# A change to a kernel

A Trainium2 kernel in raw Bass. Each change is traced through the code before it is run; then its result is given, and at the end why.

## The inputs

From the reference program:

~~~python
D_MODEL = 1024
BATCH = 1
SEQ = 512
DEPTH = 1
DEC_BATCH = 8
DEC_SEQ = 1
PAST_LEN = 1024
PAGE_SIZE = 128
MIX_WIDTH = D_MODEL
RWKV_WIDTH = MIX_WIDTH // 2
RWKV_HEAD = 64
RWKV_HEADS = RWKV_WIDTH // RWKV_HEAD
W_LORA = 64
A_LORA = 64
G_LORA = 128
RWKV_COLS = 3 * RWKV_WIDTH + W_LORA + A_LORA + G_LORA
SWA_WIDTH = MIX_WIDTH - RWKV_WIDTH
SWA_HEAD = 64
SWA_HEADS = SWA_WIDTH // SWA_HEAD
SWA_KV_HEADS = 2
KV_WIDTH = SWA_KV_HEADS * SWA_HEAD
SWA_COLS = SWA_WIDTH + 2 * KV_WIDTH
IN_COLS = RWKV_COLS + SWA_COLS
WINDOW = 128
BLOCK = 128
ROPE_THETA = 10000.0
MEM_TOKENS = 256
X_HEADS = 4
X_HEAD = 128
X_WIDTH = X_HEADS * X_HEAD
N_GROUPS = 4
EXPERTS_PER_GROUP = 8
TOP_K = 2
EXPERT_HIDDEN = 128
NORM_EPS = 1e-5
GN_EPS = 64e-5
L2_EPS = 1e-12
kernel_name = 'hymba_rwkv7_swa_sink_hmoe_step'
F32 = jnp.float32
~~~

The reference program's inputs, by name, type and shape:

~~~text
x_prompt: float32 [1, 512, 1024]
x_sample: float32 [8, 1, 1024]
mem_prompt: float32 [1, 256, 1024]
state_rwkv_shift: float32 [1, 8, 1792]
state_rwkv_wkv: float32 [1, 8, 8, 64, 64]
cache_swa_k: float32 [1, 8, 128, 2, 64]
cache_swa_v: float32 [1, 8, 128, 2, 64]
cache_mem_k: float32 [1, 8, 256, 4, 128]
cache_mem_v: float32 [1, 8, 256, 4, 128]
norm_mix: float32 [1, 1024]
w_in: float32 [1, 1024, 2560]
mu_shift: float32 [1, 1792]
w_decay0: float32 [1, 512]
w_decay_up: float32 [1, 64, 512]
a0: float32 [1, 512]
w_a_up: float32 [1, 64, 512]
w_g_up: float32 [1, 128, 512]
k_k: float32 [1, 512]
k_a: float32 [1, 512]
r_k: float32 [1, 8, 64]
ln_x_w: float32 [1, 512]
ln_x_b: float32 [1, 512]
attn_sink: float32 [1, 8]
w_out: float32 [1, 1024, 1024]
norm_cross: float32 [1, 1024]
norm_mem: float32 [1, 1024]
w_cq: float32 [1, 1024, 512]
w_ck: float32 [1, 1024, 512]
w_cv: float32 [1, 1024, 512]
w_co: float32 [1, 512, 1024]
norm_ffn: float32 [1, 1024]
w_group_router: float32 [1, 1024, 4]
b_group_router: float32 [1, 4]
w_expert_router: float32 [1, 1024, 32]
b_expert_router: float32 [1, 32]
w_exp_gate: float32 [1, 4, 8, 1024, 128]
w_exp_up: float32 [1, 4, 8, 1024, 128]
w_exp_down: float32 [1, 4, 8, 128, 1024]
norm_final: float32 [1024]
~~~

## The kernel

This version passes the check below. Parts that the changes do not touch are left out, as marked.

~~~python
from contextlib import ExitStack
import numpy as np
import concourse.bass as bass
from concourse import mybir
F32 = mybir.dt.float32
I32 = mybir.dt.int32
U32 = mybir.dt.uint32
ALU = mybir.AluOpType
ACT = mybir.ActivationFunctionType
X = mybir.AxisListType.X
P = 128
D = 1024
KD = D // P
SEQ = 512
NS = 8
NT = SEQ + NS
HALF = NT // 2
TILES = SEQ // P
# ... lines 19 to 23 left out
RW = 14
# ... lines 25 to 31 left out
KAPPA = float(np.exp(-0.5))
NEG = -1e30
NE = 32
FH = 128
PAIRS_E = 2 * NT
BS = 64
# ... lines 38 to 44 stand in the diff
FRONT_ORDER = [("proj", 12), ("proj", 13), ("proj", 14), ("lora_in", 0), ("proj", 15), ("mT", 0), ("lora", 0), ("mem", 0),
               ("proj", 4), ("proj", 5), ("proj", 6), ("proj", 7), ("proj", 0), ("pre", 0), ("proj", 1), ("pre", 1),
               ("sums", 0), ("post", 0), ("proj", 2), ("sums", 1), ("pre", 2), ("post", 1), ("proj", 3), ("proj", 8),
               ("sums", 2), ("pre", 3), ("post", 2), ("proj", 9), ("proj", 10), ("sums", 3), ("post", 3),
               ("proj", 11), ("proj", 16), ("proj", 17), ("proj", 18), ("proj", 19)]
RECUR_ORDER = [("tok", 0, 0), ("AB", 0, 0), ("AB", 0, 1), ("N0", 0, 0), ("level", 0, 0), ("level", 0, 1),
               ("sample", 0, 0)] + [("level", 0, k) for k in range(2, 6)] + [("fin", 0, 0)]
for _t in range(1, TILES):
    RECUR_ORDER += [("tok", _t, 0), ("U", _t - 1, 0)] + [("sample", 0, 1)] * (_t == 1) + \
# ... lines 54 to 67 left out
def tile_rows(t):
    return P if t < TILES else NS
def bank_plan():
# ... lines 71 to 87 left out
    for what, t, n in RECUR_ORDER:
# ... lines 89 to 96 left out
        else:
            g += {"tok": [(("tok", t, i), "a") for i in range(3)],
# ... lines 99 to 107 left out
                  "vk": [(("vtok",), "a"), (("kvout",), "a")],
# ... lines 109 to 135 left out
def small_kernel(nc, A, O):
    plan = bank_plan()
    place = {key: n for n, (key, _) in enumerate(plan)}
    rank, count = {}, {"v": 0, "a": 0}
    for key, e in plan:
        count[e] += 1
        rank[key] = (e, count[e])
# ... lines 143 to 149 stand in the diff
                start = at["_end"]
                at["_end"] = start + words
            at[name] = start
            return arena[:, start:start + words]
        at["_end"] = 0
# ... lines 155 to 158 left out
        tri = region("tri", P)
        sel = region("sel", 5 * P).rearrange("p (a t) -> p a t", a=5)
        cosT = region("cosT", NT)
        sinT = region("sinT", NT)
        misc = region("misc", MISC)
# ... lines 164 to 174 left out
        shiftS = region("shiftS", RW * NS).rearrange("p (j n) -> p j n", j=RW)
        PC = region("PC", 32).rearrange("p (c n) -> p c n", c=4)
        wS = region("wS", 32).rearrange("p (c n) -> p c n", c=4)
        hA = region("hA", KD * NT).rearrange("p (k n) -> p k n", k=KD)
        hB = region("hB", KD * NT).rearrange("p (k n) -> p k n", k=KD)
        ring = [region(f"ring{i}", 4096) for i in range(3)]
        PR = region("PR", RW * (NT + 1)).rearrange("p (j n) -> p j n", j=RW)
        SQ = region("SQ", SW * NT).rearrange("p (j n) -> p j n", j=SW)
        B0 = region("B0", 4 * NT).rearrange("p (c n) -> p c n", c=4)
        B1 = region("B1", 4 * NT).rearrange("p (c n) -> p c n", c=4)
        xreg = region("x", 5 * D)
        x = xreg.rearrange("p (t n) -> p t n", t=5)
# ... lines 187 to 193 stand in the diff
        junk = arena[:, at["B0"]:at["B0"] + D]
        prow = arena[:, at["B0"] + 1100:at["B0"] + 1100 + P]
        srow = arena[:, at["B1"]:at["B1"] + RCOLS]
        sg = arena[:, at["x"]:at["x"] + 2080].rearrange("p (c n) -> p c n", c=4)
        aa = arena[:, at["x"] + 2080:at["x"] + 4160].rearrange("p (c n) -> p c n", c=4)
        reset = arena[:, at["x"] + 4160:at["x"] + 4160 + SEQ]
        tmp = [arena[:, at["x"] + 4672 + i * NT:at["x"] + 4672 + (i + 1) * NT] for i in range(9)]
        assert at["x"] + 4672 + 9 * NT <= at["_end"] and at["tokV"] == at["x"] + 5 * D
# ... lines 202 to 204 left out
        Xi = arena[:, at["x"]:at["x"] + 1024].rearrange("p (h t) -> p h t", h=H)
        Mi = [arena[:, at["x"] + 1024 * (1 + i):at["x"] + 1024 * (2 + i)].rearrange("p (h t) -> p h t", h=H)
              for i in range(2)]
        Ni = [arena[:, at["x"] + 1024 * (3 + i):at["x"] + 1024 * (4 + i)].rearrange("p (h t) -> p h t", h=H)
# ... lines 209 to 217 left out
        SS = arena[:, at["hB"] + 2080:at["hB"] + 2080 + 2048].rearrange("p (i j) -> p i j", i=32)
# ... lines 219 to 223 left out
        svt6 = ring[0][0:NS, 0:3072].rearrange("p (a n) -> p a n", a=6)
        ysr = ring[1][0:NS, 512:1024]
        shiftO = arena[0:9, at["tokV"]:at["tokV"] + RCOLS]
        wkvO = ring[1][0:64, 0:512]
        RK = [hA.rearrange("p k n -> p (k n)")[:, i * NT:(i + 1) * NT] for i in range(2)]
        hAf = arena[:, at["hA"]:at["hA"] + KD * NT]
        vtok = hAf[:, 1040:1552].rearrange("p (t n) -> p t n", t=4)
        PTa = hAf[:, 1552:3600].rearrange("p (h a q) -> p h a q", h=H, a=2)
        PTc = arena[:, at["tokV"]:at["tokV"] + 1024].rearrange("p (h a q) -> p h a q", h=XH, a=2)
        kvO = hAf[:, 3600:3984]
        Sm = [ring[2][:, 2048 * i:2048 * (i + 1)] for i in range(2)]
        ropeT = lora[:, 0:HALF]
        SmW = [arena[:, at[f"B{1 - i}"]:at[f"B{1 - i}"] + 2048] for i in range(2)]
        ysq = ring[2][:, 0:4 * NT].rearrange("p (c n) -> p c n", c=4)
        ydev = B0
        Kc = arena[:, at["tokV"]:at["tokV"] + 1024].rearrange("p (b n) -> p b n", b=NS)
        Vc = arena[:, at["tokV"] + 1024:at["tokV"] + 2048].rearrange("p (b n) -> p b n", b=NS)
        kTs = STr[:, 0:1024].rearrange("p (b s) -> p b s", b=NS)
        QD = STr[:, 1024:1088].rearrange("p (b c e) -> p b c e", b=NS, c=4)
        sT = STr[:, 2048:2048 + 64]
        pTs = STr[:, 2112:2112 + 64]
        xn = [arena[:, at["PR"] + i * D:at["PR"] + (i + 1) * D] for i in range(2)]
        kv_ring = [arena[:, at["PR"] + (2 + i) * 1024:at["PR"] + (3 + i) * 1024].rearrange("p (a n) -> p a n", a=2)
# ... lines 247 to 249 left out
            return kv_ring[b] if b < 4 else late[b - 4]
        KT = [arena[:, at["B1"] + i * 1024:at["B1"] + (i + 1) * 1024].rearrange("p (h a s) -> p h a s", h=XH, a=2)
              for i in range(2)]
# ... lines 253 to 261 stand in the diff
        NW = len(wslots)
        we = [arena[:, w:w + 3072].rearrange("p (a n) -> p a n", a=3) for w in wslots]
        xg = [arena[:, at["hA"] + i * D:at["hA"] + (i + 1) * D] for i in range(NB3)]
        yb = [arena[0:BS, at["B0"] + i * D:at["B0"] + (i + 1) * D] for i in range(NB3)]
        xTe = [arena[:, at["PR"] + 6 * D + i * KD * BS:at["PR"] + 6 * D + (i + 1) * KD * BS]
               .rearrange("p (k n) -> p k n", k=KD) for i in range(2)]
        silu, act_f = [arena[:, at["maskAB"] + i * P:at["maskAB"] + (i + 1) * P] for i in range(2)]
        silu, act_e = silu[0:BS], act_f[0:BS]
        actT = arena[:, at["maskAB"] + 2 * P:at["maskAB"] + 2 * P + BS]
        gfin = arena[:, at["tokV"] + 1024:at["tokV"] + 2048]
        wr = STr[:, 256:256 + KD * 36].rearrange("p (k n) -> p k n", k=KD)
        rbias = STr[:, 544:580]
        ydt = [arena[:, at["ring0"] + i * 2048:at["ring0"] + (i + 1) * 2048].rearrange("p (j n) -> p j n", j=2)
               for i in range(5)]
        hBf = arena[:, at["hB"]:at["hB"] + KD * NT]
        off = [0]
        def route_region(n, dt=None):
            v = hBf[:, off[0]:off[0] + n]
            off[0] += n
            return v if dt is None else v.bitcast(dt)
        T5 = TILES + 1
        Lg = route_region(T5 * 36).rearrange("p (t n) -> p t n", t=T5)
        Le = route_region(T5 * NE).rearrange("p (t n) -> p t n", t=T5)
        Ta = route_region(T5 * NE).rearrange("p (t n) -> p t n", t=T5)
        oh = [route_region(T5 * NE).rearrange("p (t n) -> p t n", t=T5) for _ in range(2)]
        ohg = route_region(T5 * 4).rearrange("p (t n) -> p t n", t=T5)
        Mk = route_region(T5 * NE).rearrange("p (t n) -> p t n", t=T5)
        RC = route_region(6 * NE)
# ... lines 290 to 304 stand in the diff
        ids = [route_region(1, I32)[0:BS] for _ in range(NB3)]
        onesm = route_region(P)
        scrap = route_region(5)
        assert off[0] <= KD * NT
# ... lines 309 to 315 stand in the diff
        evac = {"v": sem("emptied_by_vector"), "a": sem("emptied_by_scalar")}
        s_const = sem("constants_loaded")
        s_par = sem("params_loaded")
# ... lines 319 to 353 left out
        s_cache = sem("window_rows_loaded")
        s_newkv = sem("new_window_rows_written")
# ... lines 356 to 363 left out
        s_rope = sem("keys_rotated")
        s_rw = sem("router_weights_loaded")
        s_hn = [sem(f"normed_rows_written{i}") for i in range(2)]
# ... lines 367 to 377 stand in the diff
        s_wd = [sem(f"down_loaded{i}") for i in range(NW)]
        s_osc = sem("beyond_rows_scattered")
        s_free = sem("beyond_block_may_start")
# ... lines 381 to 402 left out
        s_kvw = sem("prompt_window_rows_written")
# ... lines 404 to 415 left out
        def done(eng, key):
            e, k = rank[key]
            eng.wait_ge(evac[e], k)
# ... lines 419 to 425 left out
        block = ctx.enter_context(nc.Block())
        w_in = A["w_in"][0].rearrange("(p k) n -> p k n", k=KD)
        loads = []
        for i, grp in enumerate((3, "w_ck", "w_cv", 1, 0, 2, 4)):
# ... lines 430 to 440 left out
        for key, s, _, _ in loads:
# ... lines 442 to 451 left out
        def _(sp):
# ... lines 453 to 461 left out
            sp.dma_start(srow[0:NS, :], A["state_rwkv_shift"][0]).then_inc(s_par, 16)
            for i, name in enumerate(("norm_mix", "norm_mem", "norm_cross", "norm_ffn")):
# ... lines 464 to 466 left out
            sp.dma_start(x[0:NS, 4, :], A["x_sample"][:, 0, :]).then_inc(s_x[4], 16)
            for i in range(3):
                key, s, src, k = loads[i]
                sp.dma_start(weights(key, k), src).then_inc(s_w[s], 16)
                if i == 0:
                    sp.dma_start(arena[:, P:at["gains"]], c[:, P:at["gains"]]).then_inc(s_const, 16)
                    sp.dma_start(memX, A["mem_prompt"][0].rearrange("(t p) n -> p t n", p=P)).then_inc(s_mem, 16)
                    sp.dma_start(lora[0:64, :], A["w_decay_up"][0]).then_inc(s_const, 16)
                    sp.dma_start(lora[64:128, :], A["w_a_up"][0]).then_inc(s_const, 16)
                    sp.dma_start(gup, A["w_g_up"][0]).then_inc(s_const, 16)
            row = A["attn_sink"]
            sp.dma_start(sinks[:, 0:H], bass.AP(row.tensor, row.offset, [[0, P], [1, H]])).then_inc(s_sink, 16)
            sp.dma_start(sinks[0:64, H:H + 1], bass.AP(row.tensor, row.offset, [[0, NS], [1, H], [1, 1]])) \
# ... lines 480 to 486 left out
            sp.dma_start(O["prompt_mem_k"][0, 0].rearrange("(t p) h d -> p t (h d)", p=P), mkS).then_inc(s_mout, 16)
            done(sp, ("mv", 1))
            sp.dma_start(O["prompt_mem_v"][0, 0].rearrange("(t p) h d -> p t (h d)", p=P), mv).then_inc(s_mout, 16)
            done(sp, ("shift_out", 3))
            sp.dma_start(O["prompt_shift"][0], shiftO[0:1, :]).then_inc(s_shout, 16)
            sp.dma_start(O["sample_shift"][0], shiftO[1:9, :]).then_inc(s_shout, 16)
            for kv in "kv":
                sp.dma_start(O[f"sample_swa_{kv}"][0, :, 0:P - 1], A[f"cache_swa_{kv}"][0, :, 1:P]) \
# ... lines 495 to 502 left out
            for a in range(5):
                src = vec_d[a].rearrange("b (h j) -> (b h) j", j=HD)
                src = bass.AP(src.tensor, src.offset, [[HD, NS * H], [0, 2], [1, HD]])
# ... lines 506 to 508 left out
            sp.dma_start(O["sample_wkv"][0].rearrange("b h (u i) j -> (b h u) (i j)", u=2),
# ... lines 510 to 513 left out
            sp.wait_ge(full, place[("Y", 2)] + 1)
            sp.dma_start(ysr, ys_d).then_inc(s_ysl, 16)
            sp.wait_ge(full, place[("WT", 3)] + 1)
# ... lines 517 to 525 stand in the diff
            done(sp, ("ysT",))
            for i in range(n_early, n_early + 2):
                key, s, src, k = loads[i]
# ... lines 529 to 545 stand in the diff
            sp.wait_ge(s_fin, 1)
            for b in range(4):
                memory_load("k", b, kv_ring[b], s_kvr[b])
# ... lines 549 to 553 left out
            for b in range(4, NS):
                if b == 6:
                    for m in range(4, NS):
# ... lines 557 to 565 left out
            sp.dma_start(rbias[:, 0:4], bass.AP(b1.tensor, b1.offset, [[0, P], [1, 4]])).then_inc(s_rw, 16)
            sp.dma_start(rbias[:, 4:36], bass.AP(b2.tensor, b2.offset, [[0, P], [1, NE]])).then_inc(s_rw, 16)
            sp.dma_start(gfin, bass.AP(b3.tensor, b3.offset, [[0, P], [1, D]])).then_inc(s_rw, 16)
# ... lines 569 to 571 left out
            def load_expert(i, e, gu, dn):
                sp.dma_start(we[i][:, 0, :], wge[bass.ds(e, 1)].rearrange("a p n -> (a p) n")).then_inc(gu, 16)
                sp.dma_start(we[i][:, 1, :], wue[bass.ds(e, 1)].rearrange("a p n -> (a p) n")).then_inc(gu, 16)
                sp.dma_start(we[i][:, 2, :], wde[bass.ds(e, 1)].rearrange("a p n -> (a p) n")).then_inc(dn, 16)
            for t in range(T5):
# ... lines 577 to 584 stand in the diff
            sp.wait_ge(s_hn[0], 48)
            sp.wait_ge(s_hn[1], 32)
# ... lines 587 to 594 stand in the diff
                    sp.wait_ge(s_eid, 1)
                    load_expert(i, it * NW + i, s_wgu[i], s_wd[i])
            for i in range(NB3):
# ... lines 598 to 600 left out
            with sp.If(beyond > 0):
                with sp.Fori(0, OVER) as n:
                    sp.wait_ge(s_free, n + 1)
                    sp.wait_ge(s_eid, 1)
                    e = sp.value_load(eidI[0:1, bass.ds(n, 1)], min_val=0, max_val=NE - 1)
# ... lines 606 to 610 left out
            for t in range(T5):
                R = tile_rows(t)
                sp.dma_start(ydt[t][0:R, :, :], prow_d[t * P:t * P + R]).then_inc(s_yl[t], 16)
            for t in range(T5):
                R = tile_rows(t)
                sp.wait_ge(s_res, t + 1)
                dst = O["y_prompt"][0, t * P:(t + 1) * P, :] if t < TILES else O["y_sample"][:, 0, :]
                sp.dma_start(dst, x[0:R, t, :]).then_inc(s_out, 16)
            sp.wait_ge(s_out, 16 * (2 + T5))
        @block.gpsimd
        def _(pool):
# ... lines 622 to 624 left out
            for n in range(NCH):
                cols = slice(n * CH, (n + 1) * CH)
                inv = small[:, 8:40].rearrange("p (c n) -> p c n", c=4)[:, :, n:n + 1].to_broadcast([P, 4, CH])
# ... lines 628 to 631 left out
            def link(ins):
                chained[0] += 1
                ins.then_inc(s_pch, 1)
                pool.wait_ge(s_pch, chained[0])
            tt = pool.tensor_tensor
            pool.wait_ge(s_svl, 16 * 7)
            a_, b_, k_, w_, r_ = [sv[:, i, :].unsqueeze(1).to_broadcast([P, 32, HD]) for i in range(5)]
            tt(Stmp, SS, a_, ALU.mult).then_inc(s_sa, 1)
            link(tt(SS, SS, w_, ALU.mult))
            pool.wait_ge(s_ssa, 1)
            link(tt(Stmp, b_, ssa.unsqueeze(2).to_broadcast([P, 32, HD]), ALU.mult))
# ... lines 643 to 656 stand in the diff
            def wait(sem, value):
                pool.wait_ge(sem, value)
                pool.wait_ge(s_idx, 1)
# ... lines 660 to 665 left out
            def gather(i, b):
                pool.tensor_copy(idg[i], tokI[0:BS, bass.ds(b, 1)]).then_inc(s_idc, 1)
            def scatter_index(i, b):
                pool.tensor_copy(ids[i], pidI[0:BS, bass.ds(b, 1)]).then_inc(s_idc, 1)
            def start_gather(i, signal=None):
                pool.indirect_dma_start(xg[i][0:BS], None, hn_d, bass.IndirectOffsetOnAxis(idg[i].bitcast(U32), 0),
                                        bounds_check=NT - 1, oob_is_err=False).then_inc(signal or s_gx[i], 16)
            def start_scatter(i):
                pool.indirect_dma_start(pair_d, bass.IndirectOffsetOnAxis(ids[i].bitcast(U32), 0), yb[i], None,
                                        bounds_check=PAIRS_E - 1, oob_is_err=False).then_inc(s_ys[i], 16)
# ... lines 676 to 702 left out
            with pool.If(beyond > 0):
                pool.memset(scrap, 0.0).then_inc(s_free, 1)
                with pool.Fori(0, OVER) as n:
                    wait(s_free, n + 1)
                    pool.tensor_copy(idg[0], tokI[0:BS, bass.ds(n + NE, 1)]).then_inc(s_idc, 1)
                    pool.tensor_copy(ids[0], pidI[0:BS, bass.ds(n + NE, 1)]).then_inc(s_idc, 1)
# ... lines 709 to 712 left out
                    pool.indirect_dma_start(pair_d, bass.IndirectOffsetOnAxis(ids[0].bitcast(U32), 0), yb[0], None,
                                            bounds_check=PAIRS_E - 1, oob_is_err=False).then_inc(s_osc, 16)
# ... lines 715 to 718 left out
        def _(pe):
            last = [None]
            def mm(out, lhsT, rhs, start=True, stop=True):
                last[0] = pe.matmul(out, lhsT, rhs, start=start, stop=stop, skip_group_check=True)
            def tr(out, in_):
                n = in_.shape[0]
                last[0] = pe.transpose(out, in_, ident[0:n, 0:n])
# ... lines 726 to 764 left out
            def lora_products():
                pe.wait_ge(s_const, 64)
# ... lines 767 to 1027 left out
            pe.wait_ge(s_cache, 64)
# ... lines 1029 to 1102 left out
            def prompt_values(t):
# ... lines 1104 to 1113 left out
                for h in range(XH):
                    for a in range(2):
                        mm(o[:, h * P:(h + 1) * P], mv[:, a, h * P:(h + 1) * P], PTc[:, h, a, :], a == 0, a == 1)
                close()
            def keys_T(b):
                pe.wait_ge(s_kvr[b % 4], 16 * (b // 4 + 1))
                for st in range(2):
                    o = reuse(pe, ("ckT", b, st))
                    for h in range(XH):
                        tr(o[:, h * P:(h + 1) * P], kv_ring[b % 4][:, st, h * P:(h + 1) * P])
                    close()
            def sample_scores(b):
                done(pe, ("ckT", b, 1))
                o = reuse(pe, ("cs", b))
                for st in range(2):
                    for h in range(XH):
                        mm(o[:, 4 * st + h:4 * st + h + 1], KT[b % 2][:, h, st, :], qT[:, h, SEQ + b:SEQ + b + 1])
# ... lines 1131 to 1135 left out
            for st in range(2):
                tr(o[0:32, st * P:(st + 1) * P], csS[:, st, :])
# ... lines 1138 to 1140 left out
            for st in range(2):
                tr(o[:, st * 32:(st + 1) * 32], Sm[1][0:32, st * P:(st + 1) * P])
# ... lines 1143 to 1145 left out
            for b in range(NS):
# ... lines 1147 to 1150 left out
                for h in range(XH):
                    for st in range(2):
                        mm(o[:, 4 * b + h:4 * b + h + 1], values_of(b)[:, st, h * P:(h + 1) * P],
# ... lines 1154 to 1158 left out
            for t in range(TILES + 1):
                R = tile_rows(t)
                for n in range(2):
                    o = reuse(pe, ("wc", t, n))
                    for h in range(XH):
                        mm(o[0:R, :], yT[:, h, t * P:t * P + R], weights(("w_co",), 4)[:, h, n * 512:(n + 1) * 512],
# ... lines 1165 to 1169 left out
            for t in range(T5):
                R = tile_rows(t)
                o = reuse(pe, ("route", t))
                for k in range(KD):
                    mm(o[0:R, 0:36], hA[:, k, t * P:t * P + R], wr[:, k, :], k == 0, k == KD - 1)
# ... lines 1175 to 1188 stand in the diff
            bY = [banks[4], banks[5]]
            def rows_T(i, b, r):
                pe.wait_ge(s_gx[i % NB3], r * 32 + (i // NB3 * 16 + 16))
# ... lines 1192 to 1258 left out
        def _(act):
            chain = [0]
            def link(ins):
                chain[0] += 1
                ins.then_inc(a_ch, 1)
                act.wait_ge(a_ch, chain[0])
# ... lines 1265 to 1280 left out
            def projected(key, o):
                _, j, s = key
                dst = PR[:, j, 1 + s * HALF:1 + (s + 1) * HALF] if j < RW else SQ[:, j - RW, s * HALF:(s + 1) * HALF]
                return act.copy(dst, o[:, 0:HALF])
            def lora_sigmoid(key, o):
                name, c, s = key
                dst, bias = (sg, "w_decay0") if name == "lora_w" else (aa, "a0")
# ... lines 1288 to 1294 left out
            for what, n in FRONT_ORDER:
                if what == "proj":
                    from_psum([("proj", n, s) for s in range(2)], projected)
                elif what == "lora_in":
                    act.wait_ge(s_mix, 2)
                    link(act.activation(PR[0:64, 12, 1:1 + NT], PR[0:64, 12, 1:1 + NT], ACT.Tanh))
                    act.activation(PR[:, 13, 1:1 + NT], PR[:, 13, 1:1 + NT], ACT.Sigmoid).then_inc(s_act, 1)
# ... lines 1302 to 1321 left out
            for i in range(6):
                o = filled(act, ("svec", i))
                act.copy(svt6[:, i, :], o[0:NS, :]).then_inc(evac["a"], 1)
# ... lines 1325 to 1339 left out
            for what, t, n in RECUR_ORDER:
                if what == "vk":
                    o = filled(act, ("vtok",))
                    act.copy(vtok, o[:, :].rearrange("p (t n) -> p t n", t=4)).then_inc(evac["a"], 1)
                    o = filled(act, ("kvout",))
                    link(act.copy(kvO[:, 0:P], o[:, 0:P]))
                    act.copy(kvO[0:NS, P:3 * P], o[0:NS, P:3 * P]).then_inc(evac["a"], 1)
# ... lines 1347 to 1428 left out
            act.activation(Ta[:, :, 0:4], Ta[:, :, 0:4], ACT.Exp).then_inc(s_exp2, 1)
# ... lines 1430 to 1465 left out
        def _(dve):
            chain = [0]
            def link(ins):
                chain[0] += 1
                ins.then_inc(v_ch, 1)
                dve.wait_ge(v_ch, chain[0])
            tt, ts, stt = dve.tensor_tensor, dve.tensor_scalar, dve.scalar_tensor_tensor
# ... lines 1473 to 1478 left out
            dve.tensor_copy(shiftS, o[:, 0:RW * NS].rearrange("p (j n) -> p j n", j=RW)).then_inc(evac["v"], 1)
            def first_rows(t):
# ... lines 1481 to 1485 left out
                ts(rows, rows, ms, None, ALU.mult).then_inc(s_xn, 1)
# ... lines 1487 to 1521 left out
            def before_sums(c, mixed):
# ... lines 1523 to 1530 left out
                stt(B1[:, c, :], R_, pcol("r_k", c), K_, ALU.mult, ALU.mult).then_inc(s_rk, 1)
# ... lines 1532 to 1577 left out
            def softmax(n, rows, heads, W, sink):
# ... lines 1579 to 1585 left out
                ts(neg, mx, -1.0, None, ALU.mult).then_inc(s_max, 1)
            def normalise(n, rows, heads, W, sink):
# ... lines 1588 to 1594 left out
                tt(sm, sm, sums.unsqueeze(2).to_broadcast([rows, heads, W]), ALU.mult).then_inc(s_prob, 1)
# ... lines 1596 to 1606 left out
            for what, t, n in RECUR_ORDER:
                hs = slice(n * HALF, (n + 1) * HALF)
                if what == "sample" and n == 0:
                    dve.wait_ge(s_sa, 1)
                    dve.tensor_reduce(ssa, Stmp, X, ALU.add).then_inc(s_ssa, 1)
                elif what == "sample":
                    dve.wait_ge(s_ss, 1)
                    link(tt(Stmp, SS, sv[:, 4, :].unsqueeze(1).to_broadcast([P, 32, HD]), ALU.mult))
                    dve.tensor_reduce(sy, Stmp, X, ALU.add).then_inc(s_ss, 1)
# ... lines 1616 to 1665 left out
                elif what == "fin":
                    for key, dst in (("akv", akv), ("G", Gt)):
                        o = filled(dve, (key, t))
                        dve.tensor_copy(dst, o[:, :]).then_inc(evac["v"], 1)
# ... lines 1670 to 1709 left out
            for g in range(2):
                o = filled(dve, ("ss", g))
                dve.tensor_copy(sT.rearrange("p (b g m) -> p b g m", b=NS, g=2)[:, :, g, :],
                                o[:, 0:32].rearrange("p (b m) -> p b m", b=NS)).then_inc(evac["v"], 1)
            o = filled(dve, ("ssT",))
            ts(SmW[0][0:64, 0:P], o[0:64, 0:P], HD ** -0.5, None, ALU.mult).then_inc(evac["v"], 1)
# ... lines 1716 to 1731 left out
            def residual(key, first, gi, hkey):
# ... lines 1733 to 1740 left out
                for t in range(TILES + 1):
# ... lines 1742 to 1749 left out
                    ts(xn[t % 2][0:R, :], x[0:R, t, :], ms, None, ALU.mult).then_inc(s_xn2, 1)
# ... lines 1751 to 1753 left out
            def gained(hkey, t, gi):
                R = tile_rows(t)
                for i in range(2):
                    o = filled(dve, (hkey, t, i))
                    g = gains[:, gi, 4 * i:4 * i + 4].unsqueeze(2).to_broadcast([P, 4, R])
                    tt(hA[:, 4 * i:4 * i + 4, t * P:t * P + R],
                       o[:, :].rearrange("p (k n) -> p k n", k=4)[:, :, 0:R], g, ALU.mult).then_inc(evac["v"], 1)
            dve.wait_ge(s_kvw, 32)
            residual("wo", 0, 2, "xT2")
            for what, n in CROSS_ORDER:
                if what == "xs":
                    sm = Sm[(5 + n) % 2][:, 0:1024].rearrange("p (h s) -> p h s", h=XH)
                    for i in range(2):
                        o = filled(dve, ("xs", n, i))
                        ts(sm[:, 2 * i:2 * i + 2, :], o[:, :].rearrange("p (n s) -> p n s", n=2), P ** -0.5, None,
# ... lines 1769 to 1780 left out
            ts(Sm[1][0:32, 0:MT], o[0:32, 0:MT], P ** -0.5, None, ALU.mult).then_inc(evac["v"], 1)
# ... lines 1782 to 1786 left out
            o = filled(dve, ("co",))
            dve.tensor_copy(yT[:, 0:4, SEQ:NT], o[:, 0:4 * NS].rearrange("p (b h) -> p h b", h=XH)) \
                .then_inc(evac["v"], 1)
# ... lines 1790 to 1798 stand in the diff
                tt(Lg[0:R, t, :], o[0:R, 0:36], rbias[0:R, :], ALU.add).then_inc(evac["v"], 1)
            done(dve, ("route", 4))
            def wide(a, n):
                return a.unsqueeze(2).to_broadcast([P, T5, n])
            def first_max(src, n, top, out):
                io = iota[:, 0:n].unsqueeze(1).to_broadcast([P, T5, n])
                link(dve.tensor_reduce(top, src, X, ALU.max))
                link(tt(out, src, wide(top, n), ALU.is_lt))
                link(stt(out, out, 100.0, io, ALU.mult, ALU.add))
                link(dve.tensor_reduce(mi, out, X, ALU.min))
                link(tt(out, io, wide(mi, n), ALU.is_equal))
            lg, le = Lg[:, :, 0:4], Lg[:, :, 4:36]
            first_max(lg, 4, gmx, ohg)
            tt(Ta[:, :, 0:4], lg, wide(gmx, 4), ALU.subtract).then_inc(s_exp1, 1)
            dve.wait_ge(s_exp2, 1)
            link(dve.tensor_reduce(psel, Ta[:, :, 0:4], X, ALU.add))
            link(dve.reciprocal(psel, psel))
            link(ts(ohg, ohg, -NEG, NEG, ALU.mult, ALU.add))
            for t in range(T5):
                tt(Le[:, t, :].rearrange("p (g e) -> p g e", g=4), le[:, t, :].rearrange("p (g e) -> p g e", g=4),
                   ohg[:, t, :].unsqueeze(2).to_broadcast([P, 4, 8]), ALU.add)
            link(dve.memset(small[:, 44:45], 0.0))
            first_max(Le, NE, m1, oh[0])
            link(stt(Le, oh[0], NEG, Le, ALU.mult, ALU.add))
            first_max(Le, NE, m2, oh[1])
            tt(ee, m2, m1, ALU.subtract).then_inc(s_exp1, 1)
            for j in range(2):
                link(tt(oh[j], oh[j], wide(valid, NE), ALU.mult))
            tt(Mk, oh[0], oh[1], ALU.add).then_inc(s_mk, 1)
            dve.wait_ge(s_exp2, 2)
            link(ts(m1, ee, 1.0, None, ALU.add))
# ... lines 1830 to 1835 left out
            cnt_e = RC[:, T5 * NE:]
            link(ts(nb, cnt_e, float(BS - 1), None, ALU.add))
            link(dve.tensor_copy(nbI, nb))
            link(ts(nbI, nbI, BSHIFT, None, ALU.arith_shift_right))
            link(dve.tensor_copy(nb, nbI))
            link(ts(nb, nb, -1.0, 0.0, ALU.add, ALU.max))
            link(dve.tensor_tensor_scan(cum, zer, nb, 0.0, ALU.mult, ALU.add))
            link(tt(nb, cum, nb, ALU.subtract))
            link(stt(nb, nb, float(NE - 1), iota[:, 0:NE], ALU.add, ALU.subtract))
            rk = RC[:, 0:T5 * NE].rearrange("p (t e) -> p t e", t=T5)
            link(ts(far, rk, float(BS), None, ALU.is_ge))
            link(tt(far, far, nb.unsqueeze(1).to_broadcast([P, T5, NE]), ALU.mult))
            link(tt(far, far, iota[:, 0:NE].unsqueeze(1).to_broadcast([P, T5, NE]), ALU.add))
# ... lines 1849 to 1859 stand in the diff
            link(ts(eid[:, 0:OVER], eid[:, 0:OVER], float(NE - 1), None, ALU.min))
# ... lines 1861 to 1868 stand in the diff
                g = gains[:, 3, :].unsqueeze(2).to_broadcast([P, KD, BS])
                return tt(xTe[i % 2], bX[:, 0:KD * BS].rearrange("p (k n) -> p k n", k=KD), g, ALU.mult)
            def rows_out(i, b):
# ... lines 1872 to 1904 left out
            def combined(t):
                R = tile_rows(t)
                dve.wait_ge(s_yl[t], 16)
                link(stt(x[0:R, t, :], ydt[t][0:R, 0, :], cw[0][0:R, t:t + 1], x[0:R, t, :], ALU.mult, ALU.add))
                stt(x[0:R, t, :], ydt[t][0:R, 1, :], cw[1][0:R, t:t + 1], x[0:R, t, :], ALU.mult, ALU.add) \
                    .then_inc(s_comb, 1)
            def final_rows(t):
# ... lines 1912 to 1915 left out
                stt(x[0:R, t, :], x[0:R, t, :], ms, gfin[0:R, :], ALU.mult, ALU.mult).then_inc(s_res, 1)
            combined(0)
            for t in range(1, T5):
                combined(t)
                final_rows(t - 1)
            final_rows(T5 - 1)
# ... lines 1922 to 1926 left out
_OUTS = [('y_prompt', (1, 512, 1024)), ('y_sample', (8, 1, 1024)), ('prompt_shift', (1, 1, 1792)),
         ('prompt_wkv', (1, 1, 8, 64, 64)), ('prompt_swa_k', (1, 1, 128, 2, 64)),
         ('prompt_swa_v', (1, 1, 128, 2, 64)), ('prompt_mem_k', (1, 1, 256, 4, 128)),
         ('prompt_mem_v', (1, 1, 256, 4, 128)), ('sample_shift', (1, 8, 1792)), ('sample_wkv', (1, 8, 8, 64, 64)),
         ('sample_swa_k', (1, 8, 128, 2, 64)), ('sample_swa_v', (1, 8, 128, 2, 64))]
def tables():
    i = np.arange(P)
    ident = np.eye(P, dtype=np.float32)
    bones = (i[:, None] // HD == i[None, :] // HD).astype(np.float32)
    strict = bones * (i[:, None] < i[None, :])
    incl = bones * (i[:, None] <= i[None, :])
    diff = i[:, None] + P - np.arange(2 * P)[None, :]
    band = np.where((diff >= 0) & (diff < P), 0.0, NEG)
    tri = (i[:, None] < i[None, :]).astype(np.float32)
    swap = ((i[:, None] ^ 32) == i[None, :]).astype(np.float32)
    dup = [((i[:, None] // HD == g) & (i[:, None] % HD == i[None, :] % HD)).astype(np.float32) for g in range(2)]
    dsw = [((i[:, None] // HD == g) & ((i[:, None] % HD) ^ 32 == i[None, :] % HD)).astype(np.float32)
           for g in range(2)]
    pos = np.concatenate([np.arange(SEQ), np.full(NS, 1024)]).astype(np.float32)
    inv = (np.float32(10000.0) ** (-np.arange(32, dtype=np.float32) * np.float32(2.0) / np.float32(64)))
    ang = (pos[None, :] * inv.astype(np.float32)[:, None]).astype(np.float32)
# ... lines 1948 to 1957 stand in the diff
    import concourse.bacc as _bacc
    from concourse.bass_utils import run_bass_kernel_spmd as _run
    nc = _bacc.Bacc("TRN2", target_bir_lowering=False, num_devices=1)
    arrays, A, O = {}, {}, {}
    for name in _INS:
        a = np.ascontiguousarray(inputs[name])
        arrays[f"in_{name}"] = a
        A[name] = nc.dram_tensor(f"in_{name}", a.shape, mybir.dt.from_np(a.dtype), kind="ExternalInput").ap()
    c = tables()
    arrays["in_tables"] = c
    A["c_tables"] = nc.dram_tensor("in_tables", c.shape, F32, kind="ExternalInput").ap()
    for name, shape in _OUTS:
        O[name] = nc.dram_tensor(f"out_{name}", shape, F32, kind="ExternalOutput").ap()
    small_kernel(nc, A, O)
    r = _run(nc, [arrays], core_ids=[0])
    return tuple(r.results[0][f"out_{name}"] for name, _ in _OUTS)
~~~

## The check

Each version is built for the chip and then run in the instruction-level simulator with its race detector on. The run must end, and the outputs must be finite and agree with the reference within bounds. A version can fail by a data race, a semaphore race, a deadlock, NaN or inf, wrong values, a read of memory that it has not written, or a refusal by the build. The simulator fills memory that was never written with NaN and refuses most reads of bytes that still belong to an earlier tile.

## Change 1, to the kernel above

~~~diff
--- before.py
+++ after.py
@@ -38,7 +38,8 @@
 BSHIFT = BS.bit_length() - 1
 OVER = (PAIRS_E - 1) // BS
 NBLK = NE + OVER
-MISC = NBLK + 16
+COUNT = max(NBLK, BS)
+MISC = COUNT + 16
 BANKS = 8
 PAR_ROWS = (("mu_shift", 14), ("w_decay0", 4), ("a0", 4), ("k_k", 4), ("k_a", 4), ("r_k", 4), ("ln_x_w", 4),
             ("ln_x_b", 4))
@@ -143,7 +144,7 @@
     with ExitStack() as ctx:
         def sem(name):
             return ctx.enter_context(nc.semaphore(name))
-        arena = ctx.enter_context(nc.sbuf_tensor("arena", [P, 53150], F32))
+        arena = ctx.enter_context(nc.sbuf_tensor("arena", [P, 53166], F32))
         at = {}
         def region(name, words, start=None):
             if start is None:
@@ -187,7 +188,7 @@
         tokV = region("tokV", TILES * 512).rearrange("p (t n) -> p t n", t=TILES)
         STr = region("ST", 9 * 256)
         ST = STr.rearrange("p (s c i) -> p s c i", s=9, c=4)
-        assert at["_end"] <= 53150, at["_end"]
+        assert at["_end"] <= 53166, at["_end"]
         memT = arena[:, at["hB"]:at["hB"] + KD * MT].rearrange("p (k n) -> p k n", k=KD)
         memX = arena[:, at["hB"] + 2080:at["hB"] + 2080 + 2048].rearrange("p (t n) -> p t n", t=2)
         mkS = arena[:, at["hB"] + 2080:at["hB"] + 2080 + 1024].rearrange("p (t n) -> p t n", t=2)
@@ -253,9 +254,9 @@
         csS = STr[:, 0:64].rearrange("p (a n) -> p a n", a=2)
         cpS = STr[:, 64:128].rearrange("p (a n) -> p a n", a=2)
         qT = SQ[:, 0:4, :]
-        iota = misc[:, 0:NBLK]
-        pair_no = misc[:, NBLK:NBLK + 10].rearrange("p (t j) -> p t j", j=2)
-        valid = misc[:, NBLK + 10:NBLK + 15]
+        iota = misc[:, 0:COUNT]
+        pair_no1 = misc[:, COUNT:COUNT + 10]
+        valid = misc[:, COUNT + 10:COUNT + 15]
         NB3 = 4
         wslots = [at["ring0"] + i * 3072 for i in range(4)] + [at["SQ"], at["lora"], at["PR"], at["PR"] + 3072]
         assert at["stat"] - at["lora"] == 3072
@@ -290,15 +291,20 @@
         slot_all = route_region(T5 * NE).rearrange("p (t n) -> p t n", t=T5)
         gmx, psel, m1, m2, mi, ee = [route_region(T5) for _ in range(6)]
         cw = [route_region(T5) for _ in range(2)]
-        sl = [route_region(T5) for _ in range(2)]
-        slI = [route_region(T5, I32) for _ in range(2)]
+        J = 2 * T5
+        slot = route_region(J)
+        slot_block = route_region(J)
+        slot_blockI = route_region(J, I32)
+        in_block = route_region(J * NBLK).rearrange("p (j b) -> p j b", j=J)
+        in_row = route_region(J * BS).rearrange("p (j r) -> p j r", j=J)
         nb, cum, zer = [route_region(NE) for _ in range(3)]
         big = route_region(OVER * NE).rearrange("p (b e) -> p b e", b=OVER)
         far = route_region(T5 * NE).rearrange("p (t n) -> p t n", t=T5)
         eid = route_region(OVER + 1)
         eidI = route_region(OVER + 1, I32)
         nbI = route_region(NE, I32)
-        slot_rows = route_region(BS)
+        pid = route_region(NBLK)
+        none = route_region(NBLK)
         pidI = route_region(NBLK, I32)
         tokI = route_region(NBLK, I32)
         idg = [route_region(1, I32)[0:BS] for _ in range(NB3)]
@@ -309,7 +315,6 @@
         banks = [ctx.enter_context(nc.psum_tensor(f"bank{i}", [P, 512], F32)) for i in range(BANKS)]
         vec_d = nc.dram_tensor("vec_d", (6, NS, 512), F32, kind="Internal").ap()
         hn_d = nc.dram_tensor("hn_d", (NT, D), F32, kind="Internal").ap()
-        slot_d = nc.dram_tensor("slot_d", (NBLK * BS, 1), F32, kind="Internal").ap()
         pair_d = nc.dram_tensor("pair_d", (PAIRS_E, D), F32, kind="Internal").ap()
         ys_d = nc.dram_tensor("ys_d", (NS, 512), F32, kind="Internal").ap()
         full = sem("psum_full")
@@ -367,11 +372,7 @@
         s_mk = sem("choices_ready")
         s_exp1 = sem("router_exponents_ready")
         s_exp2 = sem("router_exponentials_done")
-        s_init = sem("slot_table_cleared")
-        s_sinit = sem("slot_table_written")
         s_slot = sem("slots_ready")
-        s_scat = sem("slots_scattered")
-        s_srow = sem("slot_rows_loaded")
         s_eid = sem("expert_ids_ready")
         s_idx = sem("row_indices_ready")
         s_wgu = [sem(f"gate_up_loaded{i}") for i in range(NW)]
@@ -517,9 +518,20 @@
             for t in range(TILES):
                 sp.dma_start(x[:, t, :], A["x_prompt"][0, t * P:(t + 1) * P, :]).then_inc(s_xr[t], 16)
             sp.dma_start(x[0:NS, 4, :], A["x_sample"][:, 0, :]).then_inc(s_xr[4], 16)
+            done(sp, ("kvout",))
+            sp.dma_start(O["prompt_swa_k"][0, 0].rearrange("p h d -> p (h d)"), kvO[:, 0:P]).then_inc(s_kvw, 16)
+            sp.dma_start(O["prompt_swa_v"][0, 0].rearrange("p h d -> p (h d)"), vtok[:, 3, :]).then_inc(s_kvw, 16)
+            for i, kv in enumerate("kv"):
+                sp.dma_start(O[f"sample_swa_{kv}"][0, :, P - 1].rearrange("b h d -> b (h d)"),
+                             kvO[0:NS, (1 + i) * P:(2 + i) * P]).then_inc(s_newkv, 16)
+            sp.wait_ge(s_newkv, 32)
             done(sp, ("wkvT",))
             for kv, dst in (("k", Kc), ("v", Vc)):
                 sp.dma_start(dst[0:P - 1, :, :], A[f"cache_swa_{kv}"][0, :, 1:P].rearrange("b p h d -> p b (h d)")) \
+                    .then_inc(s_cache, 16)
+            for kv, dst in (("k", Kc), ("v", Vc)):
+                sp.dma_start(dst[P - 1:P, :, :],
+                             O[f"sample_swa_{kv}"][0:1, :, P - 1].rearrange("a b h d -> a b (h d)")) \
                     .then_inc(s_cache, 16)
             sp.dma_start(O["prompt_wkv"][0, 0].rearrange("h i j -> i h j"),
                          wkvO.rearrange("i (h j) -> i h j", h=H)).then_inc(s_wkvo, 16)
@@ -529,17 +541,6 @@
                 if i == n_early + 1:
                     sp.wait_ge(s_wkvo, 16)
                 sp.dma_start(weights(key, k), src).then_inc(s_w[s], 16)
-            done(sp, ("kvout",))
-            sp.dma_start(O["prompt_swa_k"][0, 0].rearrange("p h d -> p (h d)"), kvO[:, 0:P]).then_inc(s_kvw, 16)
-            sp.dma_start(O["prompt_swa_v"][0, 0].rearrange("p h d -> p (h d)"), vtok[:, 3, :]).then_inc(s_kvw, 16)
-            for i, kv in enumerate("kv"):
-                sp.dma_start(O[f"sample_swa_{kv}"][0, :, P - 1].rearrange("b h d -> b (h d)"),
-                             kvO[0:NS, (1 + i) * P:(2 + i) * P]).then_inc(s_newkv, 16)
-            sp.wait_ge(s_newkv, 32)
-            for kv, dst in (("k", Kc), ("v", Vc)):
-                sp.dma_start(dst[P - 1:P, :, :],
-                             O[f"sample_swa_{kv}"][0:1, :, P - 1].rearrange("a b h d -> a b (h d)")) \
-                    .then_inc(s_cache, 16)
             def memory_load(kv, b, dst, signal):
                 src = A[f"cache_mem_{kv}"][0, b]
                 sp.dma_start(dst, src.rearrange("(a p) h d -> p a (h d)", p=P)).then_inc(signal, 16)
@@ -577,8 +578,6 @@
                 R = tile_rows(t)
                 sp.wait_ge(s_xn2, 6 + t)
                 sp.dma_start(hn_d[t * P:t * P + R, :], xn[t % 2][0:R, :]).then_inc(s_hn[t % 2], 16)
-            sp.wait_ge(s_init, 1)
-            sp.dma_start(slot_d.rearrange("(b p) a -> b (p a)", p=BS), slot_rows[0:NBLK, :]).then_inc(s_sinit, 16)
             sp.wait_ge(full, place[("wc", 4, 1)] + 1)
             for i in range(6):
                 load_expert(i, i, s_wgu[i], s_wd[i])
@@ -587,8 +586,6 @@
             sp.wait_ge(full, place[("xT3", 4, 1)] + 1)
             for i in range(6, 8):
                 load_expert(i, i, s_wgu[i], s_wd[i])
-            sp.wait_ge(s_scat, 16 * 2 * T5)
-            sp.dma_start(slot_rows[0:NBLK, :], slot_d.rearrange("(b p) a -> b (p a)", p=BS)).then_inc(s_srow, 16)
             with sp.Fori(1, NE // NW) as it:
                 for i in range(NW):
                     sp.wait_ge(s_pY, it * NW + (i + 1 - NW))
@@ -643,14 +640,6 @@
             link(tt(SS, SS, Stmp, ALU.add))
             link(tt(Stmp, k_, svv.unsqueeze(2).to_broadcast([P, 32, HD]), ALU.mult))
             tt(SS, SS, Stmp, ALU.add).then_inc(s_ss, 1)
-            pool.wait_ge(s_sinit, 16)
-            pool.wait_ge(s_slot, 1)
-            pool.wait_ge(s_const, 64)
-            for t in range(T5):
-                for j in range(2):
-                    pool.indirect_dma_start(slot_d, bass.IndirectOffsetOnAxis(slI[j][:, t:t + 1].bitcast(U32), 0),
-                                            pair_no[:, t, j:j + 1], None, bounds_check=NBLK * BS - 1,
-                                            oob_is_err=False).then_inc(s_scat, 16)
             pool.wait_ge(s_idx, 1)
             for i in range(2):
                 pool.wait_ge(s_hn[i], 16 * (3 - i))
@@ -1175,14 +1164,16 @@
                 close()
             pe.wait_ge(s_mk, 1)
             o = reuse(pe, ("ranks",))
-            for t in range(T5 + 1):
-                lhs = [(onesm, u) for u in range(min(t, T5))] + ([(tri, t)] if t < T5 else [])
-                for n, (m, u) in enumerate(lhs):
-                    mm(o[:, t * NE:(t + 1) * NE], m, Mk[:, u, :], n == 0, n == len(lhs) - 1)
+            for t in range(T5):
+                later = T5 - t
+                mm(o[:, (t + 1) * NE:(T5 + 1) * NE].rearrange("p (u e) -> p u e", u=later), onesm,
+                   Mk[:, t, :].unsqueeze(1).to_broadcast([P, later, NE]), t == 0, t == T5 - 1)
+                mm(o[:, t * NE:(t + 1) * NE], tri, Mk[:, t, :], t == 0, True)
             close()
-            pe.wait_ge(s_srow, 16)
+            pe.wait_ge(s_slot, 1)
             o = reuse(pe, ("slots",))
-            tr(o[0:BS, 0:NBLK], slot_rows[0:NBLK, :])
+            for j in range(J):
+                mm(o[0:BS, 0:NBLK], in_row[:, j, :], in_block[:, j, :], j == 0, j == J - 1)
             close()
             done(pe, ("slots",))
             bX, bG, bA = banks[0], [banks[2], banks[6]], banks[3]
@@ -1790,9 +1781,7 @@
             residual("wc", 5, 3, "xT3")
             link(dve.memset(Lg, 0.0))
             dve.memset(onesm, 1.0)
-            dve.memset(zer, 1.0)
-            dve.memset(slot_rows, 1e6).then_inc(s_init, 1)
-            dve.wait_ge(s_init, 1)
+            link(dve.memset(zer, 1.0))
             for t in range(T5):
                 R = tile_rows(t)
                 o = filled(dve, ("route", t))
@@ -1849,11 +1838,19 @@
             link(stt(slot_all, far, float(BS), rk, ALU.mult, ALU.add))
             link(ts(mi, valid, -1e6, 1e6, ALU.mult, ALU.add))
             for j in range(2):
+                sj = slot[:, j * T5:(j + 1) * T5]
                 link(tt(Ta, oh[j], slot_all, ALU.mult))
-                link(dve.tensor_reduce(sl[j], Ta, X, ALU.add))
-                link(tt(sl[j], sl[j], mi, ALU.add))
-            link(dve.tensor_copy(slI[0], sl[0]))
-            dve.tensor_copy(slI[1], sl[1]).then_inc(s_slot, 1)
+                link(dve.tensor_reduce(sj, Ta, X, ALU.add))
+                link(tt(sj, sj, mi, ALU.add))
+            link(dve.tensor_copy(slot_blockI, slot))
+            link(ts(slot_blockI, slot_blockI, BSHIFT, None, ALU.arith_shift_right))
+            link(dve.tensor_copy(slot_block, slot_blockI))
+            link(stt(slot, slot_block, float(-BS), slot, ALU.mult, ALU.add))
+            tt(in_block, iota[:, 0:NBLK].unsqueeze(1).to_broadcast([P, J, NBLK]),
+               slot_block.unsqueeze(2).to_broadcast([P, J, NBLK]), ALU.is_equal)
+            link(tt(in_row, iota[:, 0:BS].unsqueeze(1).to_broadcast([P, J, BS]),
+                    slot.unsqueeze(2).to_broadcast([P, J, BS]), ALU.is_equal))
+            tt(in_row, in_row, pair_no1.unsqueeze(2).to_broadcast([P, J, BS]), ALU.mult).then_inc(s_slot, 1)
             link(tt(big, cum.unsqueeze(1).to_broadcast([P, OVER, NE]),
                     iota[:, 0:OVER].unsqueeze(2).to_broadcast([P, OVER, NE]), ALU.is_le))
             link(dve.tensor_reduce(eid[:, 0:OVER], big, X, ALU.add))
@@ -1861,8 +1858,10 @@
             link(dve.tensor_copy(eid[:, OVER:OVER + 1], cum[:, NE - 1:NE]))
             dve.tensor_copy(eidI, eid).then_inc(s_eid, 1)
             o = filled(dve, ("slots",))
-            dve.tensor_copy(pidI[0:BS], o[0:BS, 0:NBLK]).then_inc(evac["v"], 1)
+            link(ts(none[0:BS], o[0:BS, 0:NBLK], 0.5, 1e6, ALU.is_lt, ALU.mult))
+            stt(pid[0:BS], o[0:BS, 0:NBLK], -1.0, none[0:BS], ALU.add, ALU.add).then_inc(evac["v"], 1)
             done(dve, ("slots",))
+            link(dve.tensor_copy(pidI[0:BS], pid[0:BS]))
             ts(tokI[0:BS], pidI[0:BS], 1, None, ALU.arith_shift_right).then_inc(s_idx, 1)
             bX, bG, bY = banks[0], [banks[2], banks[6]], banks[4]
             def rows_gained(i):
@@ -1948,10 +1947,10 @@
     cos = np.tile(np.cos(ang), (4, 1))
     sin = np.tile(np.concatenate([-np.sin(ang), np.sin(ang)]), (2, 1))
     misc = np.zeros((P, MISC), np.float32)
-    misc[:, 0:NBLK] = np.arange(NBLK)
+    misc[:, 0:COUNT] = np.arange(COUNT)
     tok = np.arange(TILES + 1)[None, :] * P + i[:, None]
-    misc[:, NBLK:NBLK + 10] = (2 * tok[:, :, None] + np.arange(2)).reshape(P, 10)
-    misc[:, NBLK + 10:NBLK + 15] = tok < NT
+    misc[:, COUNT:COUNT + 10] = (2 * tok[:, None, :] + np.arange(2)[:, None] + 1).reshape(P, 10)
+    misc[:, COUNT + 10:COUNT + 15] = tok < NT
     parts = [ident, bones, strict, incl, strict, incl, band, tri, swap, dup[0], dup[1], dsw[0], dsw[1], cos, sin, misc]
     return np.concatenate(parts, axis=1).astype(np.float32)
 def kernel(**inputs):
~~~

### Trace

1. The diff, in order.
 - Constants: `COUNT = max(NBLK, BS)`, `MISC = COUNT + 16`.
 - Arena size and its assert, 53150 to 53166 words.
 - `iota`, `pair_no1`, `valid` offsets in `misc`.
 - `route_region` list in hB: `sl`, `slI`, `slot_rows` leave; `slot`, `slot_block`, `slot_blockI`, `in_block`, `in_row`, `pid`, `none` arrive.
 - `slot_d` and semaphores `s_init`, `s_sinit`, `s_scat`, `s_srow` leave.
 - SP: the `kvout` stores and the last-row `Kc`/`Vc` loads move earlier; the two `slot_d` DMAs leave.
 - Pool: the index scatters and three waits leave.
 - PE: the `ranks` matmuls are regrouped; `slots` becomes ten accumulating matmuls.
 - DVE: memsets, slot arithmetic and `pid` decoding.
 - `tables()`: `misc` contents.

2. Sizes. NT = 520, PAIRS_E = 1040, OVER = 1039 // 64 = 16, NBLK = 48. COUNT = 64, MISC = 80 against 64 before, so 16 words more, which is what the arena gains. 53166 * 4 = 212664 bytes per partition. The Trainium skill's SBUF page gives about 208 KiB usable, 212992 bytes. A small margin remains for this tensor, and no other SBUF tensor is printed.

3. Does the hB list still fit 4160 words? Lg 180, Le 160, Ta 160, oh 320, ohg 20, Mk 160, RC 192: 1192. slot_all 160, six of 5, cw 10: 1392. slot, slot_block, slot_blockI 30: 1422. in_block 480, in_row 640: 2542. nb/cum/zer 96, big 512, far 160: 3310. eid, eidI, nbI 66: 3376. pid, none, pidI, tokI 192: 3568. idg, ids 8, onesm 128, scrap 5: 3709. It fits. The list now reaches further over `SS` (hB+2080 to 4128), but the old list, of 2547 words, also ended inside `SS`, and DVE's writes follow `residual("wc", ...)`. The sample store's own ordering is in left-out lines; no new evidence against it.

4. Tables. `iota` holds 0..63. `(2 * tok[:, None, :] + np.arange(2)[:, None] + 1)` has shape (128, 2, 5), so column j*5+t holds 2*tok+j+1. `slot[:, j * T5:(j + 1) * T5]` uses the same order. The layouts match.

5. SP move. Could `done(sp, ("kvout",))` before `done(sp, ("wkvT",))` block something its producer needs? ACT evacuates it in the `vk` step of `RECUR_ORDER`; the late weight loads and the cache loads come after. The position of `vk` is left out, so freedom from a cycle is not proved, but no printed line makes kvout depend on them. The four `s_cache` increments still total 64 for `pe.wait_ge(s_cache, 64)`. The read-back of the DRAM rows follows `sp.wait_ge(s_newkv, 32)`, the full count of two DMAs. The last rows are written after `wkvT`, as are rows 0..126 of the same columns.

6. Removed waits. With `slot_d` gone, `s_init`, `s_sinit`, `s_scat` and `s_srow` lose both sides. Pool next meets `pool.wait_ge(s_idx, 1)`, incremented after `tokI`. `onesm` is written before `s_mk` on DVE, and PE waits for `s_mk`. `link(dve.memset(zer, 1.0))` precedes the scan. These close.

7. The `ranks` bank, run by hand; o is one 2 KiB bank, all matmuls write 128 partitions.
 - t=0, later=5: `onesm` writes columns 32..191 with start=True. Bits of the bank are cleared, then set on 32..191; each of five blocks holds the column sum S0.
 - t=0: `mm(o[:, t * NE:(t + 1) * NE], tri, Mk[:, t, :], t == 0, True)` writes columns 0..31, again with start=True.

 Does the second start harm the first? The Trainium skill's PSUM page says a `first_mm` matmul clears the written-bits over the entire 2 KiB bank for the quadrants it writes, not only over its output columns. The data S0 in 32..191 stays but its bits are clear.
 - t=1, later=4: `onesm`, start False, columns 64..191. Bits clear, so S1 overwrites S0 and sets the bits.
 - t=1: `tri`, start False, columns 32..63. Bits clear, so tri·Mk1 overwrites S0.
 - t=2: columns 96..191 add S2 to S1; tri·Mk2 adds to S1 in 64..95.
 - t=4: columns 160..191 end as S1+S2+S3+S4; columns 128..159 as S1+S2+S3 plus tri·Mk4.

 S0 is missing everywhere. `stop=True` has no effect that restores it. The old code completed each column group before the next start, so its bank-wide clears did not touch an unfinished sum.

8. Consequence for slots. Tile 0 ranks start from 0 per expert, and so do tile 1 ranks. Tile 0 places 256 choices over 32 experts, about 8 each, and tile 1 the same. Pairs of the two tiles with equal expert and rank get one `slot`, and the counts `cnt_e` are also short by S0.

9. The `slots` product. For one (block, row), PE sums `in_row * in_block` over 128 partitions and ten j with one start at j=0, an ordinary accumulation into columns 0..47. With unique slots it yields the one pair number plus 1, exact in fp32. With a collision it yields p+q+2. DVE subtracts 1, giving p+q+1: tile 0 has pairs 0..255 and tile 1 has 256..511, so the result is some other pair, at most 767. That value is in bounds and the slot computes and scatters a wrong row. Pairs p and q lose their own slots; several hundred pairs are affected.

10. What does the output then read? `pair_d` is Internal DRAM, and its printed writers are the indirect scatters to `ids`; none initialises it. The rows of tile 0 and tile 1 pairs that lost a slot are written only if some other sum happens to name them. A sum of one tile 0 and one tile 1 pair is at least 257, so colliding tile 0 pairs below that receive nothing from such sums. `sp.dma_start(ydt[t][0:R, :, :], prow_d[...])` loads those rows (the definition of `prow_d` is left out; its shape and use fit a view of `pair_d`). They still hold the NaN fill. `combined(0)` multiplies by `cw` and adds into `x`.

11. Remaining DVE arithmetic. Invalid rows get slot 1e6: block 15625, row 0, so `in_block` is all zero for them. The `arith_shift_right` acts on int32 `slot_blockI`. `link(stt(slot, slot_block, float(-BS), slot, ...))` is exact. `in_block` is unlinked, but the third op carrying `s_slot` is later on a strict FIFO engine, after a wait on the op following `in_block`. An empty slot gives 0 - 1 + 1e6 = 999999, token 499999, beyond NT-1 and skipped with `oob_is_err=False`. `none` is linked before `stt`, and `done(dve, ("slots",))` covers `pid`. Each DVE instruction reads one PSUM tensor at most.

12. Weighing. Space, semaphores and slot arithmetic show no fault; the kvout move is only partly visible. The second start in the `ranks` bank wipes the bits of an open sum on every schedule. The forecast is lost rank offsets, colliding slots, and unwritten `pair_d` rows whose NaN the `ydt` loads read; finite wrong values would be the alternative if those rows were filled elsewhere.

Verdict before the run: it produces NaN or inf (chance of passing: 16 in 100).

### Result

The version failed with a data race.

~~~text
RaceCondition: Single-core race (core 0)
WRITE(pair_d) without proper synchronization with prior op WRITE(pair_d) that updates rows_scattered0 to 16, but this WRITE only waited on rows_scattered0 >= 0. Both are SDMA packets (numbered per (queue, engine) ring, over the whole run, in the order their producers registered them): prior is packet #5 on SWDGE queue 0 (qPoolDynamic) engine 2; current is packet #7 on SWDGE queue 0 (qPoolDynamic) engine 4: different SDMA engines of one queue, and nothing but a waited semaphore orders packets across engines. Remedy: wait the earlier DMA's semaphore before issuing the later one, or keep every pa [cut]
Prior Instruction I-495 :  PL DMACopy out=[dt.float32@pair_d_set:[[1024, 1040], [1, 1024]]] in=[dt.float32@arena_set+37532:[[53166, 64], [1, 1024]], dt.uint32@arena_set+14242:[[53166, 64], [1, 1]], R[Pool_val_1039_493]] queue=qPoolDynamic mode=Copy oob_is_err=False cce_op=AluOpType.bypass single_packet=False ant_dge_precooked=False  update:S[rows_scattered0]+=16
Current Instruction I-531 :  PL DMACopy out=[dt.float32@pair_d_set:[[1024, 1040], [1, 1024]]] in=[dt.float32@arena_set+38556:[[53166, 64], [1, 1024]], dt.uint32@arena_set+14243:[[53166, 64], [1, 1]], R[Pool_val_1039_529]] queue=qPoolDynamic mode=Copy oob_is_err=False cce_op=AluOpType.bypass single_packet=False ant_dge_precooked=False  update:S[rows_scattered1]+=16
~~~

## Trying a fix

Step 7 found the fault: the `tri` matmul's second start in `ranks`. Its colliding slots, decoded as in step 9, can repeat a row, so the scatters I-495 (`rows_scattered0`) and I-531 (`rows_scattered1`) write `pair_d` rows unordered. The message's remedy is cut. `ranks` needs one start.

~~~diff
--- before.py
+++ after.py
@@ -1169,5 +1169,5 @@
                 mm(o[:, (t + 1) * NE:(T5 + 1) * NE].rearrange("p (u e) -> p u e", u=later), onesm,
                    Mk[:, t, :].unsqueeze(1).to_broadcast([P, later, NE]), t == 0, t == T5 - 1)
-                mm(o[:, t * NE:(t + 1) * NE], tri, Mk[:, t, :], t == 0, True)
+                mm(o[:, t * NE:(t + 1) * NE], tri, Mk[:, t, :], False, True)
             close()
             pe.wait_ge(s_slot, 1)
~~~

The first `onesm` matmul clears the bank's bits and sets them on columns 32 to 191. The `tri` matmul then overwrites columns 0 to 31, whose bits are clear, and every later matmul adds. Ranks regain tile 0's counts, slots become unique, and scatters write disjoint rows. Counts and space do not change. The remaining risk is a fault that the race hid in the slot decoding or the moved `kvout` transfers; both traced clean where printed. Chance of passing: 88 in 100.

The patched version passed the check.

The run confirms that the one changed start flag clears the check, with the moved `kvout` stores and the new slot decoding in place; the patched version was not run on a chip. It does not show how many slots collided before. The patch cures the fault: the sums in `ranks` change, and the counts `cnt_e` with them, so "Counts and space do not change" holds only for semaphore counts and space. It adds no wait and gives up no overlap or part of the change. No other printed place needs the same mend.

## Why change 1 failed

The rule comes from the Trainium skill's PSUM page: a matmul with start clears the written-bits of its whole 2 KiB bank in the quadrants it writes. Before the change, unique pair numbers, hence disjoint rows, protected scatters that overlap. A chip would be harmed: the bank-wide clear is measured on trn2 and gives wrong numbers without an error, and writes on different SDMA engines are unordered.

The trace in hindsight. Steps 7 and 8 found the cause; steps 9, 10 and 12 stopped at the wrong consequence. Step 9 said a collision makes a slot scatter "some other pair", but never asked whether another block scatters that row too. `start_scatter` signals a separate `s_ys[i]` for each buffer, and nothing printed orders writes to the same row; distinct `ids` are what makes the overlap safe. The `ydt` loads, where step 10 placed the NaN, come later in execution, and the run stopped at the race. Whether NaN would follow is not run.

Step 9's bound of 767 is also false. It pairs tile 0 with tile 1 only. Tile 2's ranks begin at tile 1's count, so an expert with more choices in tile 0 than in tile 1 can make tile 0 and tile 2 collide, with a sum up to 255+767+1 = 1023. Tile 3 can be reached likewise, up to 1279, which is beyond `PAIRS_E-1`. The range of step 8, tiles 0 and 1 only, is too narrow for the same reason.

To carry over. When a change regroups matmuls of one PSUM bank, list every start in each 32-partition quadrant of the bank and check that none falls between a partial sum there and a matmul that still adds to it. When the result becomes scatter indices, check first whether duplicates make unordered scatters write one row.
